# A change to a kernel

A Trainium2 kernel in Tile for eight cores. Each change is traced through the code before it is run; then its result is given, and at the end why.

## The inputs

From the reference program:

~~~python
D_MODEL = 1024
BATCH = 1
SEQ = 512
DEPTH = 2
GRID_W = 64
CTX_LEN = 256
CONV_WIDTH = 512
CONV_K = 31
N_HEADS = 8
QK_DIM = 64
V_DIM = 2 * QK_DIM
ATTN_WIDTH = N_HEADS * V_DIM
QK_COLS = N_HEADS * 2 * QK_DIM
D_FF = 4 * D_MODEL
ROPE_BASE = 10000.0
N_FREQ_AXIS = QK_DIM // 4
Q_BLOCK = 128
EPS = 1e-6
CONV_OFF = 0
Q_OFF = CONV_OFF + 2 * CONV_WIDTH
K_OFF = Q_OFF + QK_COLS
V_OFF = K_OFF + QK_COLS
GATE_OFF = V_OFF + ATTN_WIDTH
IN_COLS = GATE_OFF + 2 * D_MODEL
kernel_name = "hybrid_conformer_diffattn_dit_block"
_drawn_inputs = setup_float32
def setup_float32(seed: int = 0) -> dict:
    key = jax.random.key(0)
    ks = jax.random.split(key, 26)
    f = jnp.float32
    nrm = lambda k, shape, s: (jax.random.normal(k, shape, f) * s).astype(f)
    return {
        "x": nrm(ks[0], (BATCH, SEQ, D_MODEL), 1.0),
        "c": nrm(ks[1], (BATCH, D_MODEL), 1.0),
        "ctx": nrm(ks[2], (BATCH, CTX_LEN, D_MODEL), 1.0),
        "c_ctx": nrm(ks[3], (D_MODEL,), 1.0),
        "w_ada": nrm(ks[4], (DEPTH, D_MODEL, 6 * D_MODEL), 0.5 * D_MODEL ** -0.5),
        "b_ada": nrm(ks[5], (DEPTH, 6 * D_MODEL), 0.02),
        "norm1_g": 1.0 + nrm(ks[6], (DEPTH, D_MODEL), 0.02),
        "w_in": nrm(ks[7], (DEPTH, D_MODEL, IN_COLS), D_MODEL ** -0.5),
        "b_gate": nrm(ks[8], (DEPTH, 2 * D_MODEL), 0.02),
        "q_norm_g": 1.0 + nrm(ks[9], (DEPTH, QK_DIM), 0.02),
        "k_norm_g": 1.0 + nrm(ks[10], (DEPTH, QK_DIM), 0.02),
        "lam_q": nrm(ks[11], (DEPTH, 2, QK_DIM), 0.1),
        "lam_k": nrm(ks[12], (DEPTH, 2, QK_DIM), 0.1),
        "attn_norm_g": 1.0 + nrm(ks[13], (DEPTH, V_DIM), 0.02),
        "w_dw": nrm(ks[14], (DEPTH, CONV_K, CONV_WIDTH), CONV_K ** -0.5),
        "b_dw": nrm(ks[15], (DEPTH, CONV_WIDTH), 0.02),
        "conv_ln_g": 1.0 + nrm(ks[16], (DEPTH, CONV_WIDTH), 0.02),
        "conv_ln_b": nrm(ks[17], (DEPTH, CONV_WIDTH), 0.02),
        "w_conv_out": nrm(ks[18], (DEPTH, CONV_WIDTH, D_MODEL), CONV_WIDTH ** -0.5),
        "w_attn_out": nrm(ks[19], (DEPTH, ATTN_WIDTH, D_MODEL), ATTN_WIDTH ** -0.5),
        "w_out": nrm(ks[20], (DEPTH, D_MODEL, D_MODEL), D_MODEL ** -0.5),
        "norm2_g": 1.0 + nrm(ks[21], (DEPTH, D_MODEL), 0.02),
        "w_mlp1": nrm(ks[22], (DEPTH, D_MODEL, D_FF), D_MODEL ** -0.5),
        "w_mlp2": nrm(ks[23], (DEPTH, D_FF, D_MODEL), D_FF ** -0.5),
    }
def setup_float32(seed=0):
    import zlib
    import numpy as np
    out = dict(_drawn_inputs(seed))
    spreads = {}
    factors = {'norm1_g': 8.0,
     'b_gate': 8.0,
     'q_norm_g': 8.0,
     'k_norm_g': 8.0,
     'lam_q': 6.775,
     'lam_k': 5.47,
     'attn_norm_g': 8.0,
     'b_dw': 8.0,
     'conv_ln_g': 8.0,
     'conv_ln_b': 8.0,
     'norm2_g': 4.277}
    for name, (base, spread) in spreads.items():
        noise = np.random.default_rng([zlib.crc32(name.encode()), seed]).standard_normal(out[name].shape)
        drawn = base * np.exp(spread * noise) if base else spread * noise
        out[name] = __import__('jax').numpy.asarray(drawn.astype(out[name].dtype))
    for name, factor in factors.items():
        out[name] = (out[name] * factor).astype(out[name].dtype)
    return out
def setup_inputs():
    return {k: jnp.asarray(v).astype(jnp.bfloat16) for k, v in setup_float32(0).items()}
~~~

## The kernel

This version passes the check below. Parts that the changes do not touch are left out, as marked.

~~~python
import math
import numpy as np
import concourse.bass as bass
from concourse import mybir
from concourse.masks import make_identity
bf = mybir.dt.bfloat16
f32 = mybir.dt.float32
f32r = mybir.dt.float32r
i32 = mybir.dt.int32
AF = mybir.ActivationFunctionType
ALU = mybir.AluOpType
AX = mybir.AxisListType
GROUPS = [list(range(8))]
EPS = 1e-6
P = 128
MAGIC = float(0x5F3759DF)
def input_shard_spec():
    eight = ("core_a", "core_b", "hbm")
    return {
        "w_mlp1": (None, None, eight),
        "w_mlp2": (None, eight, None),
        "w_out": (None, None, eight),
# ... lines 23 to 30 left out
def _rope_tables():
    inv = 10000.0 ** (-np.arange(16, dtype=np.float64) / 16)
    t = np.arange(512)
    ang = np.concatenate([(t // 64)[:, None] * inv, (t % 64)[:, None] * inv], -1)
    c, s = np.cos(ang), np.sin(ang)
    tab = np.stack([np.concatenate([c, c], -1), np.concatenate([s, -s], -1)], 1)
    return tab.astype(np.float32)
def kernel(tc, ins, outs):
    nc = tc.nc
    pid = nc.partition_id()
    V, A, T, Gp, S = nc.vector, nc.scalar, nc.tensor, nc.gpsimd, nc.sync
    out = outs[0]
    cp = tc.alloc_tile_pool(name="cp", bufs=1)
    wp = tc.alloc_tile_pool(name="wp", bufs=1)
    wk = tc.alloc_tile_pool(name="wk", bufs=2)
    ps = tc.alloc_tile_pool(name="ps", bufs=2, space=bass.MemoryType.PSUM)
    pools = {}
    def big(name="big"):
        return ps.tile([P, 2, 512], f32, name=name, tag="big", bufs=2)
    def mm(shape, dt=f32, name="mm"):
        return ps.tile(shape, dt, name=name, tag="mm", bufs=2)
    def sm(shape, dt=f32, name="sm"):
        return ps.tile(shape, dt, name=name, tag="sm", bufs=2)
    def gather(dst, src, pat, stream, a2a=False):
        with tc.collective(replica_groups=GROUPS, shared_outs=[dst], sems=1, stream=stream) as cc:
            (recv,) = cc.sems
            kw = {"rearrange": pat} if a2a else {"repeat": pat}
            inc = cc.remote_dma_broadcast_einops(dst, src, remote_sem=recv, **kw)
            cc.wait_inc(recv, inc, acquire=[dst])
    def act(o, i, f, **k):
        return A.activation(o, i, f, **k)
    def tt(o, a, b, op, e=None):
        return (e or V).tensor_tensor(out=o, in0=a, in1=b, op=op)
    def ts(o, a, s1, s2, o1, o2, e=None):
        return (e or V).tensor_scalar(o, a, s1, s2, o1, o2)
    def stt(o, a, s, b, o1, o2):
        return V.scalar_tensor_tensor(out=o, in0=a, scalar=s, in1=b, op0=o1, op1=o2)
    def rsqrt(v, shape):
        y = wk.tile(shape, f32, name="nwy", tag="nwy", bufs=4)
        t = wk.tile(shape, f32, name="nwt", tag="nwt", bufs=4)
        ts(y[:].bitcast(i32), v.bitcast(i32), -0.5, MAGIC, ALU.mult, ALU.add)
        for _ in range(2):
            tt(t[:], y[:], y[:], ALU.mult)
            stt(t[:], t[:], -0.5, v, ALU.mult, ALU.mult)
            stt(y[:], t[:], 1.5, y[:], ALU.add, ALU.mult)
        return y
    free = dict(P=0.0, V=0.0, A=0.0, G=0.0, D=0.0)
    ev = {}
    stages = []
    def add(g, off=0.0, chained=True):
        a = next(g, None)
        if a is not None:
            stages.append([g, off, chained, 0.0, a])
    def place(t, ops):
        for o in ops:
            if isinstance(o, list):
                t = max(place(t, [q]) for q in o)
            elif o[0] == "X":
                t += o[1]
            else:
                s = max(t, free[o[0]])
                free[o[0]] = s + o[1]
                t = s + o[1] + 0.12
        return t
    def first(ops):
        return ops[0][0][0] if isinstance(ops[0], list) else ops[0][0]
    def run_all(until):
        while stages and not (until is not None and all(k in ev for k in until)):
            best = None
            for s in stages:
                needs, ops, _ = s[4]
                if any(k not in ev for k in needs):
                    continue
                t = max([s[3]] + [ev[k] for k in needs])
                t = max(t, free.get(first(ops), 0.0))
                if best is None or t + s[1] < best[0]:
                    best = (t + s[1], t, s)
            assert best is not None, [s[4] for s in stages]
            _, t, s = best
            needs, ops, sig = s[4]
            end = place(t, ops)
            print('ATOM', round(t,2), round(end,2), s[0].__name__, s[0].gi_yieldfrom.__name__ if s[0].gi_yieldfrom else '', ops, needs)
            if s[2]:
                s[3] = end
            for k in sig:
                ev[k] = end
            s[4] = next(s[0], None)
            if s[4] is None:
                stages.remove(s)
    rope_t = nc.inline_tensor(_rope_tables(), name="rope_t")
    cr = cp.tile([16, P], bf, name="cr")
    S.dma_start(cr[0:8, :], ins["c"][0].rearrange("(k p) -> k p", p=P))
    S.dma_start(cr[8:16, :], ins["c_ctx"].rearrange("(k p) -> k p", p=P))
    pre = tc.alloc_tile_pool(name="pre", bufs=1)
    wada_in = ins["w_ada"]
    wada_t = wp.tile([P, 8, 4, P], bf, name="wada_p", tag="ada0")
    wada_p = wada_t[:].rearrange("p k j n -> p (k j n)")[:, 0:2048].rearrange("p (k n) -> p k n", n=256)
    S.dma_start(wada_p, wada_in[0, :, bass.ds(pid * 256, 256)].rearrange("(k p) n -> p k n", p=P))
    xt = [pre.tile([P, 2, 1024], bf, name=f"xt{c}") for c in range(3)]
# ... lines 130 to 132 left out
    crn = cp.tile([24, P], bf, name="crn")
    S.dma_start(crn[0:8, :], ins["norm1_g"][0].rearrange("(k p) -> k p", p=P))
    S.dma_start(crn[8:24, :], ins["b_ada"][0, 0:2048].rearrange("(k p) -> k p", p=P))
    ropet = cp.tile([P, 4, 2, 64], f32, name="ropet")
    gb = cp.tile([P, 2, 2, 64], bf, name="gb")
    lqk = cp.tile([P, 2, 4, 64], bf, name="lqk")
# ... lines 139 to 144 left out
    def colsl(t, i, off):
        return t[i, :, bass.ds(pid * P + off, P)].rearrange("(k p) n -> p k n", p=P)
    W = [dict(), dict()]
    def hold(t):
        V.memset(t[0:1], 0.0)
    def alloc(i, nm, shape, pool=None):
        W[i][nm] = (pool or wp).tile(shape, bf, name=f"{nm}{i}", tag=nm if nm != "ada" else f"ada{i}", bufs=2 if nm in ("m1", "m2") else 1)
        return W[i][nm]
    rows = cp.tile([64, P], bf, name="rows")
    BASE = dict(n1=(0, 1), n2=(2, 1), ada=(4, 6), gate=(16, 2), an=(20, 1), bdw=(22, 1), lng=(24, 1), lnb=(26, 1), dw=(28, 15), dwl=(58, 1))
    def col(q, i, j=0):
        return BASE[q][0] + i * BASE[q][1] + j
    def load_rows():
        S.dma_start(rows[0:2, :], ins["norm1_g"][:, bass.ds(pid * P, P)])
        S.dma_start(rows[2:4, :], ins["norm2_g"][:, :])
        S.dma_start(rows[4:16, :], ins["b_ada"].rearrange("i (j d) -> (i j) d", j=6)[:, bass.ds(pid * P, P)])
        S.dma_start(rows[16:20, :], ins["b_gate"].rearrange("i (j d) -> (i j) d", j=2)[:, bass.ds(pid * P, P)])
        S.dma_start(rows[20:22, :], ins["attn_norm_g"][:, :])
        for n, nm in enumerate(("b_dw", "conv_ln_g", "conv_ln_b")):
            S.dma_start(
                rows[22 + 2 * n : 24 + 2 * n, :].rearrange("o (t c) -> o t c", t=2),
                ins[nm][:, :].unsqueeze(1).to_broadcast([2, 2, 64]),
            )
        for i in range(2):
            S.dma_start(
                rows[28 + 15 * i : 43 + 15 * i, :].rearrange("j (t c) -> j t c", t=2),
                ins["w_dw"][i, 0:30, :].rearrange("(j t) c -> j t c", t=2),
            )
        S.dma_start(rows[58:60, 0:64], ins["w_dw"][:, 30, :])
    ordered = tc.manual_schedule(engines={mybir.EngineType.PE, mybir.EngineType.Activation, mybir.EngineType.DVE})
    with ordered:
        ident = cp.tile([P, P], f32, name="ident")
        make_identity(nc, ident[:])
        identb = cp.tile([P, P], bf, name="identb")
        V.tensor_copy(identb[:], ident[:])
        warm = cp.tile([P, 1], f32, name="warm")
        V.memset(warm[:], 0.0)
        act(warm[:], warm[:], AF.Tanh)
        Gp.memset(rows[:], 0.0)
        onesb = cp.tile([P, 1], bf, name="onesb")
        Gp.memset(onesb[:], 1.0)
        mask2 = cp.tile([P, 2], bf, name="mask2")
        Gp.memset(mask2[:], 0.0)
        Gp.memset(mask2[0:64, 0:1], 1.0)
        Gp.memset(mask2[64:128, 1:2], 1.0)
        ones_r = cp.tile([P, P], f32r, name="ones_r")
        Gp.memset(ones_r[:].bitcast(f32), 1.0)
        oneth = cp.tile([P, 2, P], f32r, name="oneth")
# ... lines 193 to 195 left out
        zx = cp.tile([P, 544], bf, name="zx")
        Gp.memset(zx[:], 0.0)
        zc = cp.tile([P, 288], bf, name="zc")
        Gp.memset(zc[:], 0.0)
        i64b = cp.tile([P, 64], bf, name="i64b")
        Gp.tensor_copy(i64b[0:64, :], ident[0:64, 0:64])
        Gp.tensor_copy(i64b[64:128, :], ident[64:128, 64:128])
        cs = cp.tile([P, 8, 4], bf, name="cs")
        mrecv = cp.tile([P, 8, 2, 2], f32, name="mrecv")
        mod0 = cp.tile([P, 16, 2], f32, name="mod0")
        g1f = cp.tile([P, 8, 2], f32, name="g1f")
        def conditioning():
# ... lines 208 to 210 left out
            cT = cp.tile([P, 16], f32, name="cT")
            cth = cp.tile([P, 16], f32, name="cth")
            V.tensor_copy(cT[:], crp[:])
            act(cth[:], cT[:, 0:16], AF.Tanh, scale=0.5)
            ch = cp.tile([P, 16], f32, name="ch")
# ... lines 216 to 225 left out
            msend = cp.tile([P, 2, 2], f32, name="msend")
            mlo = cp.tile([P, 2, 2], f32, name="mlo")
# ... lines 228 to 233 left out
            for j in range(3):
                S.dma_start(tq[:, :, j * P : j * P + P], colsl(ins["w_in"], 0, 1024 + j * 1024))
            for j, nm in enumerate(("wq", "wk", "wv")):
                ev[nm] = free["D"] + 2.0 + 1.46 * (j + 1)
            free["D"] += 4.4
            direct(0, "conv")
            direct(0, "gate")
            load_rows()
            ev["rows"] = free["D"] + 4.0
            for nm in ("xo", "ada", "co", "ao", "wo"):
                direct(0, nm)
# ... lines 245 to 247 left out
            cN = cp.tile([P, 24], f32, name="cN")
# ... lines 249 to 251 left out
        wqr = pre.tile([P, 8, 384], f32r, name="wqr")
        hxr = pre.tile([P, 8, 768], f32r, name="hxr")
        hxb0 = wp.tile([P, 8, 768], bf, name="hxb0", tag="ada1")
        ssx = pre.tile([P, 3, 2], f32, name="ssx")
        dgx = {}
        def xstat(c):
            yield [f"xt{c}"], [[("A", 1.04), ("V", 1.14)]], [f"ss{c}"]
            junk = pre.tile([P, 1024], bf, name="junk", tag="junk", bufs=2)
            act(junk[:], xt[c][:, 0, :], AF.Square, accum_out=ssx[:, c, 0:1])
            junk2 = pre.tile([P, 1024], bf, name="junk2", tag="junk", bufs=2)
            V.scalar_tensor_tensor(out=junk2[:], in0=xt[c][:, 1, :], scalar=1.0, in1=xt[c][:, 1, :], op0=ALU.mult, op1=ALU.mult, accum_out=ssx[:, c, 1:2])
        def xscale(c0, n):
            m = 2 * n
            yield [f"ss{c0 + q}" for q in range(n)], [("V", 2.0 + 0.4 * n)], [f"dgx{c0 + q}" for q in range(n)]
            v = wk.tile([P, m], f32, name="v0", tag="v0")
            ts(v[:], ssx[:, c0 : c0 + n, :].rearrange("p c t -> p (c t)"), 1.0 / 1024, EPS, ALU.mult, ALU.add)
            r = rsqrt(v[:], [P, m])
            rh = wk.tile([P, m], bf, name="rh", tag="rh")
            rl = wk.tile([P, m], f32, name="rlo", tag="rlo")
            V.tensor_copy(rh[:], r[:])
            tt(rl[:], r[:], rh[:], ALU.subtract)
            for q in range(n):
                dgx[c0 + q] = pre.tile([P, 2, 2, P], bf, name=f"dgx{c0 + q}")
                for t in range(2):
                    V.tensor_scalar_mul(dgx[c0 + q][:, t, 0, :], identb[:], r[:, 2 * q + t : 2 * q + t + 1])
                    V.tensor_scalar_mul(dgx[c0 + q][:, t, 1, :], identb[:], rl[:, 2 * q + t : 2 * q + t + 1])
        def xturn(c):
            st = 1 if c == 2 else 0
            for k2 in range(4):
                yield ["mod0", f"dgx{c}"], [("P", 0.55), [("V", 0.45), ("A", 0.45)]], ([f"hx{c}"] if k2 == 3 else [])
                pt = mm([P, 2, 256], name="xp")
                for kk in range(2):
                    for t in range(2):
                        for q in range(2):
                            T.matmul(
                                pt[:, kk, t * P : t * P + P], xt[c][:, t, (2 * k2 + kk) * P : (2 * k2 + kk + 1) * P], dgx[c][:, t, q, :],
                                start=q == 0, stop=q == 1,
                            )
                for kk in range(2):
                    k = 2 * k2 + kk
                    o = hxr[:, k, c * 256 : c * 256 + 256]
                    if kk == 0:
                        V.tensor_scalar(o, pt[:, kk, :], g1f[:, k, st : st + 1], mod0[:, k, st : st + 1], ALU.mult, ALU.add)
                    else:
                        act(o, pt[:, kk, :], AF.Identity, scale=g1f[:, k, st : st + 1], bias=mod0[:, k, st : st + 1])
            yield [], [("G", 1.9)], [f"hxb{c}"]
            Gp.tensor_copy(hxb0[:, :, c * 256 : c * 256 + 256], hxr[:, :, c * 256 : c * 256 + 256].bitcast(f32))
        def convert_w():
            yield ["wq"], [("V", 0.65)], ["cq"]
            V.tensor_copy(wqr[:, :, 0:P], W[0]["qkv"][:, :, 0:P])
            yield ["wk"], [("V", 0.65)], ["ck"]
            V.tensor_copy(wqr[:, :, P : 2 * P], W[0]["qkv"][:, :, P : 2 * P])
            yield ["wv"], [("A", 0.95)], ["cv"]
            act(wqr[:, :, 2 * P : 3 * P], W[0]["qkv"][:, :, 2 * P : 3 * P], AF.Copy)
        lam_init = [0.8 - 0.6 * math.exp(-0.3 * i) for i in range(2)]
        nlam = cp.tile([P, 2], f32, name="nlam")
        pv = cp.tile([P, 64], f32, name="pv")
        def small_tables():
            yield ["rope"], [("G", 0.6), ("V", 0.35), ("A", 0.15), ("V", 0.8)], ["nlam"]
            lprod = wk.tile([P, 4, 64], f32, name="lprod", tag="ya", bufs=1)
            tt(lprod[:], lqk[:, 0], lqk[:, 1], ALU.mult, Gp)
            lsum = cp.tile([P, 4], f32, name="lsum")
            V.tensor_reduce(lsum[:], lprod[:], AX.X, ALU.add)
            act(lsum[:], lsum[:], AF.Exp)
            for i in range(2):
                tt(nlam[:, i : i + 1], lsum[:, 2 * i + 1 : 2 * i + 2], lsum[:, 2 * i : 2 * i + 1], ALU.subtract)
                V.tensor_scalar_add(nlam[:, i : i + 1], nlam[:, i : i + 1], -lam_init[i])
            yield ["rows"], [("P", 0.1), ("V", 0.15)], ["pv"]
            rowp = sm([P, 64], bf, name="rowp")
            T.transpose(rowp[:], rows[:], identb[0:64, 0:64])
            V.tensor_copy(pv[:], rowp[:])
        ctab, stab, gq, diag, attg, hb = [], [], [], [], [], []
        def rope_tables(i):
            yield ["rope"] + (["qk00", "qk01"] if i else []), [("G", 1.0)], (["g4"] if i == 0 else [])
            g4 = cp.tile([P, 2, 2, 64], f32, name=f"g4{i}")
            for c in range(2):
                Gp.tensor_scalar_mul(g4[:, 0, c, :], gb[:, i, 0, :], 0.125)
                Gp.tensor_copy(g4[:, 1, c, :], gb[:, i, 1, :])
            gq.append(g4)
            yield [], [("G", 5.5)], [f"tab{i}"]
            ct = cp.tile([P, 4, 4, 64], f32, name=f"ct{i}", tag="ct")
            sn = cp.tile([P, 4, 4, 64], f32, name=f"sn{i}", tag="sn")
            g4v = g4[:].rearrange("p a c e -> p (a c) e")
            for t in range(4):
                tt(ct[:, t], g4v, ropet[:, t, 0, :].unsqueeze(1).to_broadcast([P, 4, 64]), ALU.mult, Gp)
                tt(sn[:, t], g4v, ropet[:, t, 1, :].unsqueeze(1).to_broadcast([P, 4, 64]), ALU.mult, Gp)
            ctab.append(ct)
            stab.append(sn)
        def conv_tables(i):
            yield ["pv"], [("V", 0.4), [("V", 1.2), ("G", 3.3)]], [f"dg{i}"]
            hbt = cp.tile([P, 18], f32, name=f"hbt{i}")
            V.tensor_scalar_mul(hbt[:, 0:1], pv[:, col("lng", i) : col("lng", i) + 1], 0.5)
            V.tensor_scalar_mul(hbt[:, 1:2], pv[:, col("lnb", i) : col("lnb", i) + 1], 0.5)
            V.tensor_scalar_mul(hbt[:, 2:17], pv[:, col("dw", i) : col("dw", i) + 15], 0.5)
            V.tensor_scalar_mul(hbt[:, 17:18], pv[:, col("dwl", i) : col("dwl", i) + 1], 0.5)
            ag_ = cp.tile([P, 3], f32, name=f"attg{i}")
            V.tensor_scalar_mul(ag_[:, 0:1], pv[:, col("an", i) : col("an", i) + 1], 1.0 - lam_init[i])
            V.tensor_scalar_mul(ag_[:, 1:3], pv[:, col("gate", i) : col("gate", i) + 2], 0.5)
            dg = cp.tile([P, 16, 64], bf, name=f"dg{i}", tag="dg")
            for j in range(16):
                (V if j % 2 else Gp).tensor_scalar_mul(dg[:, j, :], i64b[:], hbt[:, 2 + j : 3 + j])
            diag.append(dg)
            attg.append(ag_)
            hb.append(hbt)
        modo = [cp.tile([P, 6, 2], f32, name=f"modo{i}") for i in range(2)]
        gxh = [cp.tile([P, 2], f32, name=f"gxh{i}") for i in range(2)]
        g2p = [cp.tile([P, 2], f32, name=f"g2p{i}") for i in range(2)]
        g1p = cp.tile([P, 2], f32, name="g1p")
        def own_mods(i, j0):
            for j in range(j0, 6, 2):
                yield [f"ada{i}{j + 1}", "pv"], [("P", 0.8), ("V", 0.4)], ([f"mods{i}"] if j == 4 else [])
                po = sm([P, 2, 4], name="po")
                for jj in range(2):
                    for k in range(8):
                        T.matmul(po[:, jj, :], W[i]["ada"][:, k, j + jj - j0, :], cs[:, k, :], start=k == 0, stop=k == 7)
                lo = wk.tile([P, 2, 2], f32, name="mlo2", tag="mlo2", bufs=2)
                tt(lo[:], po[:, :, 2:4], pv[:, col("ada", i, j) : col("ada", i, j) + 2].unsqueeze(2).to_broadcast([P, 2, 2]), ALU.add)
                tt(modo[i][:, j : j + 2, :], po[:, :, 0:2], lo[:], ALU.add)
            V.tensor_scalar_mul(gxh[i][:], modo[i][:, 2, :], 0.5)
            ts(g2p[i][:], modo[i][:, 4, :], 1.0, pv[:, col("n2", i) : col("n2", i) + 1], ALU.add, ALU.mult)
            if i == 1:
                ts(g1p[:], modo[i][:, 1, :], 1.0, pv[:, col("n1", i) : col("n1", i) + 1], ALU.add, ALU.mult)
        xown = cp.tile([P, 768], f32, name="xown0")
        xo = pre.tile([P, 6, P], bf, name="xo")
        xcur = {c: xown[:, c * 256 : c * 256 + 256] for c in range(3)}
        def own_x():
            yield ["xo"], [("P", 0.5), ("A", 0.8)], ["xown"]
            xop = mm([P, 768], bf, name="xop")
            for t in range(6):
                T.transpose(xop[:, t * P : t * P + P], xo[:, t, :], identb[:])
            act(xown[:], xop[:], AF.Copy)
# ... lines 383 to 409 left out
        def make(i, nm):
            shape, cost, f = parts(i, nm)
            t = None if shape is None else alloc(i, nm, shape, pools["mid"] if nm in ("m1", "m2") else None)
            return f(t)
        def direct(i, nm):
            cost = parts(i, nm)[1]
            for dst, src, key in make(i, nm):
                S.dma_start(dst, src)
                free["D"] += cost
                ev[key] = free["D"] + 2.0
        def paced(i, nm, need):
            cost = parts(i, nm)[1]
            yield need, [("D", cost), ("X", 2.0)], ["_ld"]
            ld = make(i, nm)
            for k, (dst, src, key) in enumerate(ld):
# ... lines 425 to 431 left out
                if k == len(ld) - 1 or nm == "ada":
                    ev[key] = free["D"] + 2.0
        def gtile(c, name):
            return pools["mid"].tile([P, 8, 256], bf, name=name, tag=f"gt{c}", bufs=2)
        SEND = [("X", 0.75), ("D", 1.46), ("X", 0.35)]
        TINY = [("X", 0.6), ("D", 0.03), ("X", 0.6)]
        def qkv(i, c, hx, w):
            need = ["cq", "ck", "cv", f"hx{c}", "tab0"] if i == 0 else ["qkvw1", f"hg1{c}", "tab1", "v0_5"]
            if c == 2 and i == 0:
                need = need[:-1] + ["g4"]
            yield need, [("P", 3.2), ("A", 0.48), ("V", 1.9 if c < 2 else 1.3), ("V", 1.5), ("V", 0.7)], []
            pq = big()
            w = w or W[i]["qkv"]
            for t in range(2):
                for k in range(8):
                    T.matmul(pq[:, t, 0:384], hx(k, t), w[:, k, :], start=k == 0, stop=k == 7)
            sq = wk.tile([P, 2, 256], f32, name="sq", tag="sq", bufs=1)
            act(sq[:], pq[:, :, 0:256], AF.Square)
            act(vt[:, 2 * c : 2 * c + 2, :], pq[:, :, 256:384], AF.Copy)
            qa = wk.tile([P, 2, 256], f32, name="qa", tag="qa", bufs=2)
            if c < 2:
                qb = wk.tile([P, 2, 256], f32, name="qb", tag="qb", bufs=1)
                ct = ctab[i][:, 2 * c : 2 * c + 2].rearrange("p t a e -> p t (a e)")
                sn = stab[i][:, 2 * c : 2 * c + 2].rearrange("p t a (h e) -> p t a h e", h=2)
                tt(qa[:], pq[:, :, 0:256], ct, ALU.mult)
                pv4 = pq[:, :, 0:256].rearrange("p t (a h e) -> p t a h e", h=2, e=32)
                qb4 = qb[:].rearrange("p t (a h e) -> p t a h e", h=2, e=32)
                for h in range(2):
                    tt(qb4[:, :, :, h, :], pv4[:, :, :, 1 - h, :], sn[:, :, :, 1 - h, :], ALU.mult)
                tt(qa[:], qa[:], qb[:], ALU.add, Gp)
            else:
                tt(qa[:], pq[:, :, 0:256], gq[i][:].rearrange("p a c e -> p (a c e)").unsqueeze(1).to_broadcast([P, 2, 256]), ALU.mult)
            ssq = wk.tile([P, 2, 4], f32, name="ssq", tag="ssq")
            V.tensor_reduce(ssq[:], sq[:].rearrange("p t (a e) -> p t a e", e=64), AX.X, ALU.add)
            v = wk.tile([P, 8], f32, name="vq", tag="vq")
            ts(v[:], ssq[:].rearrange("p t a -> p (t a)"), 1.0 / 64, EPS, ALU.mult, ALU.add)
            r = rsqrt(v[:], [P, 8])
            tt(
                qa[:].rearrange("p t (a e) -> p (t a) e", e=64),
                qa[:].rearrange("p t (a e) -> p (t a) e", e=64),
                r[:].unsqueeze(2).to_broadcast([P, 8, 64]), ALU.mult,
            )
            yield [], [("P", 1.0), ("A", 0.55)], [f"qk{i}{c}"]
            pt = mm([P, 2, 256], name="qkp")
            for t in range(2):
                for a in range(2):
                    T.transpose(pt[:, a, t * P : t * P + P], qa[:, t, a * P : a * P + P], ident[:])
            act(qT[:, c * 256 : c * 256 + 256], pt[:, 0, :], AF.Copy)
            act(kT[:, c * 256 : c * 256 + 256], pt[:, 1, :], AF.Copy)
        def attend(i, chunks, done):
            units = [(c, t) for c in chunks for t in range(2)]
            st = [dict() for _ in units]
            chs = {}
            key = lambda s, n: f"{s}{i}_{n}"
            def scores(n, cc):
                c, t = units[n]
# ... lines 488 to 491 left out
                sp = ps.tile([P, 1024], f32, name="sp", tag="big", bufs=2)
# ... lines 493 to 499 left out
            def soft(n, cc):
# ... lines 501 to 505 left out
                if cc == 0:
                    d["s2"] = wk.tile([P, 2], f32, name="s2", tag="s2", bufs=3)
                    d["nm"] = wk.tile([P, 2], f32, name="nm", tag="nm", bufs=3)
# ... lines 509 to 511 left out
                e = wk.tile([P, 768], bf, name=f"e{cc}", tag=f"e{cc}")
                act(e[:, 0 : nk * P], sp[:, 0 : nk * P], AF.Exp, bias=nm[:, cc : cc + 1], accum_out=d["s2"][:, cc : cc + 1])
                d["E"].append(e)
            def weight(n):
# ... lines 516 to 519 left out
                if t == 0:
                    chs[c] = dict(
                        rsv=wk.tile([P, 2], f32, name="rsv", tag="rsv"),
                        ssa=wk.tile([P, 2], f32, name="ssa", tag="ssa"),
                        osb=wk.tile([P, 2, P], f32, name="osb", tag="osb"),
                    )
                s2 = d["s2"]
                rs = wk.tile([P, 2], f32, name="rs", tag="rs", bufs=3)
                V.reciprocal(rs[:], s2[:])
                rat = wk.tile([P, 1], f32, name="rat", tag="rat", bufs=3)
                stt(rat[:], s2[:, 0:1], rs[:, 1:2], nlam[:, i : i + 1], ALU.mult, ALU.mult)
                w = wk.tile([P, 768], bf, name="w", tag="w")
# ... lines 532 to 534 left out
            def turn(n):
                c, t = units[n]
                d = st[n]
                nk = 6 if c < 2 else 2
                yield [key("w", n)], [("P", 0.07 * nk), ("A", 0.2 + 0.35 * nk / 6)], [key("t", n)]
                wtp = mm([P, 768], bf, name="wtp")
                for k in range(nk):
                    T.transpose(wtp[:, k * P : k * P + P], d["w"][:, k * P : k * P + P], identb[:])
                wt = wk.tile([P, 768], bf, name="wt", tag="wt")
                act(wt[:, 0 : nk * P], wtp[:, 0 : nk * P], AF.Copy)
                d["wt"] = wt
            def value(n):
                c, t = units[n]
                d = st[n]
                lo, nk = (0, 6) if c < 2 else (4, 2)
                yield [key("t", n)], [("P", 0.07 * nk), ("A", 0.55)], [key("v", n)]
                po = sm([P, P], name="po_att")
                for k in range(nk):
                    T.matmul(po[:], d["wt"][:, k * P : k * P + P], vt[:, lo + k, :], start=k == 0, stop=k == nk - 1)
                h = chs[c]
                act(h["osb"][:, t, :], po[:], AF.Copy, scale=h["rsv"][:, t : t + 1])
                junk = wk.tile([P, P], f32, name="junka", tag="junka", bufs=1)
                act(junk[:], po[:], AF.Square, scale=h["rsv"][:, t : t + 1], accum_out=h["ssa"][:, t : t + 1])
            def finish(c, n):
                yield [key("v", n)], [("V", 1.5), ("V", 0.4)], [key("f", n)]
                h = chs[c]
                v = wk.tile([P, 2], f32, name="va", tag="va")
                ts(v[:], h["ssa"][:], 1.0 / 128, EPS, ALU.mult, ALU.add)
                r = rsqrt(v[:], [P, 2])
                on = wk.tile([P, 2, P], bf, name="on", tag="on")
                for t in range(2):
                    V.tensor_scalar_mul(on[:, t, :], h["osb"][:, t, :], r[:, t : t + 1])
                h["on"] = on
            def ship(c, n):
                yield [key("f", n)], [("P", 0.15), ("A", 0.3)] + SEND, [f"ag{i}{c}"]
                op = mm([P, 256], bf, name="op")
                for t in range(2):
                    T.transpose(op[:, t * P : t * P + P], chs[c]["on"][:, t, :], identb[:])
                dst = wk.tile([P, 256], bf, name="atT", tag="atT", bufs=2)
                act(dst[:], op[:], AF.Copy, scale=attg[i][:, 0:1])
                ag = gtile(c, "ag")
                gather(ag[:], dst[:], "R p f -> S p R f", c)
                done[c] = ag
            N = len(units)
# ... lines 579 to 607 left out
        def conv_in(i, s0, n, hx, zp, off, need, key):
            yield need, [("P", 1.05 * n / 256), ("A", 0.2 + 0.2 * n / 256), ("V", 0.6 * n / 256)], [key]
            pc = mm([P, 512], name="pc")
            for k in range(8):
                T.matmul(pc[:, 0:n], W[i]["conv"][:, k, :], hx(k, s0, n), start=k == 0, stop=k == 7)
            th = wk.tile([64, 512], bf, name="cth_", tag="cth_", bufs=1)
            act(th[:, 0:n], pc[64:128, 0:n], AF.Tanh, scale=0.5)
            stt(zp[0:64, 16 + off : 16 + off + n], th[:, 0:n], 1.0, pc[0:64, 0:n], ALU.add, ALU.mult)
            V.tensor_copy(zp[64:128, 15 + off : 15 + off + n], zp[0:64, 16 + off : 16 + off + n])
        def conv_taps(i, zp, n, o, res, need, key):
# ... lines 618 to 626 left out
            zb = wk.tile([P, 2, 256], bf, name="zb", tag="zb")
# ... lines 628 to 631 left out
        def conv_norm(i, streams, need):
# ... lines 633 to 646 left out
            snd = wk.tile([P, 2 * nt], f32, name="snd", tag=f"snd{i}", bufs=1)
            V.tensor_copy(snd[:], pst[:, 0 : 2 * nt])
            rcv = wk.tile([P, 8, 2 * nt], f32, name="rcv", tag=f"rcv{i}", bufs=1)
            gather(rcv[:], snd[:], "R p f -> S p R f", "z")
            yield [], [("V", 2.6)], []
            tot = wk.tile([P, nt, 2], f32, name="tot", tag=f"tot{i}", bufs=1)
            V.tensor_reduce(tot[:].rearrange("p t q -> p (t q)"), rcv[:].rearrange("p r f -> p f r"), AX.X, ALU.add)
            V.tensor_scalar_mul(tot[:], tot[:], 1.0 / 512)
            msq = wk.tile([P, nt], f32, name="msq", tag=f"msq{i}", bufs=1)
            tt(msq[:], tot[:, :, 0], tot[:, :, 0], ALU.mult)
            v = wk.tile([P, nt], f32, name="vz", tag=f"vz{i}", bufs=1)
            stt(v[:], tot[:, :, 1], EPS, msq[:], ALU.add, ALU.subtract)
            r = rsqrt(v[:], [P, nt])
            rn = wk.tile([P, nt, 2], f32, name="rn", tag=f"rn{i}", bufs=1)
            V.tensor_copy(rn[:, :, 0], r[:])
            stt(rn[:, :, 1], tot[:, :, 0], -1.0, r[:], ALU.mult, ALU.mult)
            for n, (o, tb) in enumerate(blocks):
                yield [], [("G", 1.3)], [f"dgr{i}{n}"]
                dgr = wk.tile([P, 2, 2, P], f32r, name="dgr", tag="dgr", bufs=2)
# ... lines 666 to 677 left out
                th = wk.tile([P, P], f32, name="lth", tag="lth", bufs=1)
                u = wk.tile([P, P], f32, name="lu", tag="lu", bufs=1)
# ... lines 680 to 684 left out
            zg = pools["mid"].tile([P, 8, zw], bf, name="zg", tag="zg", bufs=1)
            gather(zg[:], zn[:, 0:zw], "R p f -> S p R f", "z")
            pools["zg"] = zg
        def gates(i, s0, n, hx, need, key):
            for j in range(2):
                yield need + [f"gate{i}", f"dg{i}"], [("P", 1.05 * n / 256), ("A", 0.2 + 0.2 * n / 256)], [key + str(j)]
                pg = mm([P, 512], name="pg")
                for k in range(8):
                    T.matmul(pg[:, 0:n], W[i]["gate"][:, k, j * P : j * P + P], hx(k, s0, n), start=k == 0, stop=k == 7)
                act(ga[:, j, s0 : s0 + n], pg[:, 0:n], AF.Tanh, scale=0.5, bias=attg[i][:, 1 + j : 2 + j])
        def yconv(i, o, n, h, s0, need, key):
            yield need + [f"zg{i}", f"co{i}"], [("P", 1.05 * n / 256), ("V", 0.35)], [key]
            zg = pools["zg"]
            py = mm([P, 256], name="py")
            rw = slice(h * 64, h * 64 + 64)
            for r in range(8):
                T.matmul(py[:, 0:n], W[i]["co"][rw, r, :], zg[rw, r, o : o + n], start=r == 0, stop=r == 7)
            stt(yc[:, s0 : s0 + n], ga[:, 0, s0 : s0 + n], 1.0, py[:, 0:n], ALU.add, ALU.mult)
        def stats_send(c, x):
            yield [], [("A", 0.35), ("P", 0.1), ("V", 0.1)] + TINY, []
            sq = wk.tile([P, 256], bf, name="nsq", tag="nsq", bufs=1)
            act(sq[:], x, AF.Square)
            pn = sm([P, 2], name="pn")
            for t in range(2):
                T.matmul(pn[:, t : t + 1], sq[:, t * P : t * P + P], onesb[:], start=True, stop=True)
            sn = wk.tile([P, 2], f32, name="sns", tag=f"sns{c}", bufs=2)
            V.tensor_copy(sn[:], pn[:])
            rc = wk.tile([P, 8, 2], f32, name="rc", tag=f"rc{c}", bufs=2)
            gather(rc[:], sn[:], "R p f -> S p R f", c)
            pools[f"rc{c}"] = rc
        def norm_send(c, x, gcol, scol, name, key):
            yield [], [("V", 2.2)], []
            rc = pools[f"rc{c}"]
            tot = wk.tile([P, 2], f32, name="ntot", tag="ntot")
            V.tensor_reduce(tot[:], rc[:].rearrange("p r f -> p f r"), AX.X, ALU.add)
            v = wk.tile([P, 2], f32, name="nv", tag="nv")
            ts(v[:], tot[:], 1.0 / 1024, EPS, ALU.mult, ALU.add)
            r = rsqrt(v[:], [P, 2])
            dg = wk.tile([P, 2, P], f32r, name="ndg", tag=f"ndg{c}", bufs=1)
            for t in range(2):
                V.tensor_scalar_mul(dg[:, t, :], ident[:], r[:, t : t + 1])
            yield [], [("P", 0.2), ("V", 0.7)] + SEND, [key]
            pb = mm([P, 256], name="npb")
            T.matmul(pb[:], ones_r[:], dg[:].rearrange("p t e -> p (t e)"), start=True, stop=True)
            h = wk.tile([P, 256], f32, name="nh", tag="nh", bufs=1)
            tt(h[:], x, pb[:], ALU.mult)
            hb_ = wk.tile([P, 256], bf, name="nhb", tag="nhb", bufs=2)
            ts(hb_[:], h[:], gcol, scol, ALU.mult, ALU.add)
            hg = gtile(c, name)
            gather(hg[:], hb_[:], "R p f -> S p R f", c)
            pools[f"hg{c}"] = hg
        def chain(i, c, ags):
# ... lines 737 to 743 left out
            ya = wk.tile([P, 256], f32, name="ya", tag="ya", bufs=1)
            stt(ya[:], ga[:, 1, c * 256 : c * 256 + 256], 1.0, py[:], ALU.add, ALU.mult)
            m = wk.tile([P, 256], bf, name="m", tag="m", bufs=2)
# ... lines 747 to 753 left out
            xn = wk.tile([P, 256], f32, name="xa", tag=f"xa{c}", bufs=1)
# ... lines 755 to 758 left out
            at = wk.tile([P, 4, 256], bf, name="at", tag=f"at{c}", bufs=1)
            for f2 in range(2):
# ... lines 761 to 767 left out
                rl = wk.tile([P, 2, 256], f32, name="rl", tag="rl", bufs=2)
# ... lines 769 to 775 left out
            for d4 in range(2):
                yield [f"m2{i}"], [("P", 2.1), [("A", 0.5), ("V", 0.6)]] + ([] if d4 == 0 else SEND), [f"pr{i}{c}{d4}"]
                if part is None:
                    part = pools["mid"].tile([P, 8, 256], bf, name="part", tag=f"part{min(c, 1)}", bufs=1)
# ... lines 780 to 796 left out
            xb = wk.tile([P, 256], f32, name="xb", tag=f"xb{c}", bufs=1)
# ... lines 798 to 805 left out
            else:
# ... lines 807 to 810 left out
                fo = wk.tile([P, 2, P], bf, name="fo", tag="on")
                V.tensor_copy(fo[:], pf[:])
                fg = pools["mid"].tile([P, 2, 8, P], bf, name="fg", tag=f"gt{c}", bufs=2)
                gather(fg[:], fo[:], "R p t c -> S p t R c", c)
                S.dma_start(out[0, c * 256 : c * 256 + 256, :].rearrange("(t p) d -> p t d", p=P), fg[:].rearrange("p t r c -> p t (r c)"))
        qT = cp.tile([P, 768], f32r, name="qT")
        kT = cp.tile([P, 768], f32r, name="kT")
        vt = cp.tile([P, 6, P], bf, name="vt")
        z1 = cp.tile([P, 384], f32, name="z1")
        zn = cp.tile([P, 384], bf, name="zn")
        ga = cp.tile([P, 2, 768], bf, name="ga")
        yc = cp.tile([P, 768], f32, name="yc")
        hx0 = lambda k, s0, n: hxb0[:, k, s0 : s0 + n]
        hx1 = lambda k, s0, n: hxg[s0 // 256][:, k, :]
        hxg = {}
# ... lines 826 to 836 left out
        for c in (2, 0, 1):
            add(qkv(0, c, lambda k, t, c=c: hxr[:, k, c * 256 + t * P : c * 256 + t * P + P], wqr), 0.3)
# ... lines 839 to 842 left out
        pools["mid"] = tc.alloc_tile_pool(name="mid", bufs=1, reuse_waits="tile")
# ... lines 844 to 852 left out
        add(own_mods(0, 2), 1.5)
        def alias(need, keys):
            yield need, [("X", 0.0)], keys
        for c, o, n, h, s0, ab in ((0, 0, 256, 0, 0, "ab"), (1, 0, 256, 1, 256, "ab"), (2, 256, 128, 0, 512, "a"), (2, 256, 128, 1, 640, "b")):
# ... lines 857 to 866 left out
        def loads1():
            for nm, need in (
                ("qkv", ["m20", "cq", "ck", "cv"]), ("conv", ["ci0x", "ci0c"]), ("ada", ["g0x1", "g0c1", "ci0x", "ci0c"]), ("gate", ["g0x1", "g0c1"]),
                ("m1", []), ("m2", []), ("co", ["yc00a", "yc01a", "yc02a", "yc02b"]), ("ao", ["mg00", "mg01", "mg02"]), ("wo", ["wout00", "wout01", "wout02"]),
            ):
                yield from paced(1, nm, need)
        add(loads1(), 0.3)
        def rope1():
            yield ["tp0x"], [("X", 0.0)], []
            yield from rope_tables(1)
        add(rope1(), 0.5)
        def late():
            yield ["tp0x", "tp0c", "zg0"], [("X", 0.0)], []
            yield from conv_tables(1)
            yield from own_mods(1, 0)
        add(late(), 0.5)
        ags1, zbs1 = {}, []
        for c in (0, 1, 2):
            add(qkv(1, c, lambda k, t, c=c: hxg[c][:, k, t * P : t * P + P], None), 0.2)
        for c in (0, 1):
            add(conv_in(1, c * 256, 256, hx1, zx, c * 256, ["conv1", f"hg1{c}", "tp0x"], f"ci1{c}"), 0.5)
            add(gates(1, c * 256, 256, hx1, [f"hg1{c}", "yc00a", "yc01a", f"mg0{c}"], f"ga1{c}"), 1.0)
        add(conv_taps(1, zx, 256, 0, zbs1, ["ci10", "ci11"], "tp1"), 0.5)
        add(conv_norm(1, zbs1, ["tp1"]), 0.2)
# ... lines 891 to 900 left out
~~~

## The check

Each version is built for the chip and then run in the instruction-level simulator with its race detector on. The run must end, and the outputs must be finite and agree with the reference within bounds. A version can fail by a data race, a semaphore race, a deadlock, NaN or inf, wrong values, a read of memory that it has not written, or a refusal by the build. The simulator fills memory that was never written with NaN and refuses most reads of bytes that still belong to an earlier tile. Tile gives a tile its slot at its first write; tiles of one tag take their slots in the order in which the code first writes them, while other ready work may be reordered; a deadlock over slots is found when the kernel is built.

## Change 1, to the kernel above

~~~diff
--- before.py
+++ after.py
@@ -50,7 +50,7 @@
     def mm(shape, dt=f32, name="mm"):
         return ps.tile(shape, dt, name=name, tag="mm", bufs=2)
     def sm(shape, dt=f32, name="sm"):
-        return ps.tile(shape, dt, name=name, tag="sm", bufs=2)
+        return ps.tile(shape, dt, name=name, tag="sm", bufs=1)
     def gather(dst, src, pat, stream, a2a=False):
         with tc.collective(replica_groups=GROUPS, shared_outs=[dst], sems=1, stream=stream) as cc:
             (recv,) = cc.sems
@@ -77,21 +77,28 @@
     free = dict(P=0.0, V=0.0, A=0.0, G=0.0, D=0.0)
     ev = {}
     stages = []
+    warming = []
+    wz = cp.tile([P, 512], bf, name="wz")
+    def keep_warm(n):
+        d = ps.tile([P, 512], f32, name="dum", tag="dum", bufs=1)
+        for _ in range(n):
+            T.matmul(d[:], wz[:, 0:P], wz[:], start=True, stop=True)
     def add(g, off=0.0, chained=True):
         a = next(g, None)
         if a is not None:
             stages.append([g, off, chained, 0.0, a])
-    def place(t, ops):
+    def place(t, ops, fr):
         for o in ops:
             if isinstance(o, list):
-                t = max(place(t, [q]) for q in o)
+                t = max(place(t, [q], fr) for q in o)
             elif o[0] == "X":
                 t += o[1]
             else:
-                s = max(t, free[o[0]])
-                free[o[0]] = s + o[1]
+                s = max(t, fr[o[0]])
+                fr[o[0]] = s + o[1]
                 t = s + o[1] + 0.12
         return t
+    idle = dict.fromkeys(free, 0.0)
     def first(ops):
         return ops[0][0][0] if isinstance(ops[0], list) else ops[0][0]
     def run_all(until):
@@ -102,14 +109,16 @@
                 if any(k not in ev for k in needs):
                     continue
                 t = max([s[3]] + [ev[k] for k in needs])
-                t = max(t, free.get(first(ops), 0.0))
-                if best is None or t + s[1] < best[0]:
-                    best = (t + s[1], t, s)
+                score = place(t, ops, dict(free)) - place(0.0, ops, dict(idle)) + s[1]
+                if best is None or score < best[0]:
+                    best = (score, t, s)
             assert best is not None, [s[4] for s in stages]
             _, t, s = best
             needs, ops, sig = s[4]
-            end = place(t, ops)
-            print('ATOM', round(t,2), round(end,2), s[0].__name__, s[0].gi_yieldfrom.__name__ if s[0].gi_yieldfrom else '', ops, needs)
+            gap = t - free["P"]
+            if gap > 0.5 and first(ops) == "P" and warming:
+                keep_warm(min(12, int(gap * 0.65 / 0.27)))
+            end = place(t, ops, free)
             if s[2]:
                 s[3] = end
             for k in sig:
@@ -180,6 +189,7 @@
         warm = cp.tile([P, 1], f32, name="warm")
         V.memset(warm[:], 0.0)
         act(warm[:], warm[:], AF.Tanh)
+        V.memset(wz[:], 0.0)
         Gp.memset(rows[:], 0.0)
         onesb = cp.tile([P, 1], bf, name="onesb")
         Gp.memset(onesb[:], 1.0)
@@ -236,6 +246,8 @@
             for j, nm in enumerate(("wq", "wk", "wv")):
                 ev[nm] = free["D"] + 2.0 + 1.46 * (j + 1)
             free["D"] += 4.4
+            warming.append(True)
+            keep_warm(14)
             direct(0, "conv")
             direct(0, "gate")
             load_rows()
@@ -278,7 +290,7 @@
         def xturn(c):
             st = 1 if c == 2 else 0
             for k2 in range(4):
-                yield ["mod0", f"dgx{c}"], [("P", 0.55), [("V", 0.45), ("A", 0.45)]], ([f"hx{c}"] if k2 == 3 else [])
+                yield ["mod0", f"dgx{c}"], [("P", 1.1), [("V", 0.35), ("A", 0.6)]], ([f"hx{c}"] if k2 == 3 else [])
                 pt = mm([P, 2, 256], name="xp")
                 for kk in range(2):
                     for t in range(2):
@@ -290,7 +302,7 @@
                 for kk in range(2):
                     k = 2 * k2 + kk
                     o = hxr[:, k, c * 256 : c * 256 + 256]
-                    if kk == 0:
+                    if k % 3 == 0:
                         V.tensor_scalar(o, pt[:, kk, :], g1f[:, k, st : st + 1], mod0[:, k, st : st + 1], ALU.mult, ALU.add)
                     else:
                         act(o, pt[:, kk, :], AF.Identity, scale=g1f[:, k, st : st + 1], bias=mod0[:, k, st : st + 1])
@@ -435,49 +447,52 @@
             return pools["mid"].tile([P, 8, 256], bf, name=name, tag=f"gt{c}", bufs=2)
         SEND = [("X", 0.75), ("D", 1.46), ("X", 0.35)]
         TINY = [("X", 0.6), ("D", 0.03), ("X", 0.6)]
-        def qkv(i, c, hx, w):
-            need = ["cq", "ck", "cv", f"hx{c}", "tab0"] if i == 0 else ["qkvw1", f"hg1{c}", "tab1", "v0_5"]
-            if c == 2 and i == 0:
-                need = need[:-1] + ["g4"]
-            yield need, [("P", 3.2), ("A", 0.48), ("V", 1.9 if c < 2 else 1.3), ("V", 1.5), ("V", 0.7)], []
-            pq = big()
-            w = w or W[i]["qkv"]
-            for t in range(2):
-                for k in range(8):
-                    T.matmul(pq[:, t, 0:384], hx(k, t), w[:, k, :], start=k == 0, stop=k == 7)
-            sq = wk.tile([P, 2, 256], f32, name="sq", tag="sq", bufs=1)
-            act(sq[:], pq[:, :, 0:256], AF.Square)
-            act(vt[:, 2 * c : 2 * c + 2, :], pq[:, :, 256:384], AF.Copy)
-            qa = wk.tile([P, 2, 256], f32, name="qa", tag="qa", bufs=2)
-            if c < 2:
-                qb = wk.tile([P, 2, 256], f32, name="qb", tag="qb", bufs=1)
-                ct = ctab[i][:, 2 * c : 2 * c + 2].rearrange("p t a e -> p t (a e)")
-                sn = stab[i][:, 2 * c : 2 * c + 2].rearrange("p t a (h e) -> p t a h e", h=2)
-                tt(qa[:], pq[:, :, 0:256], ct, ALU.mult)
-                pv4 = pq[:, :, 0:256].rearrange("p t (a h e) -> p t a h e", h=2, e=32)
-                qb4 = qb[:].rearrange("p t (a h e) -> p t a h e", h=2, e=32)
-                for h in range(2):
-                    tt(qb4[:, :, :, h, :], pv4[:, :, :, 1 - h, :], sn[:, :, :, 1 - h, :], ALU.mult)
-                tt(qa[:], qa[:], qb[:], ALU.add, Gp)
-            else:
-                tt(qa[:], pq[:, :, 0:256], gq[i][:].rearrange("p a c e -> p (a c e)").unsqueeze(1).to_broadcast([P, 2, 256]), ALU.mult)
-            ssq = wk.tile([P, 2, 4], f32, name="ssq", tag="ssq")
-            V.tensor_reduce(ssq[:], sq[:].rearrange("p t (a e) -> p t a e", e=64), AX.X, ALU.add)
-            v = wk.tile([P, 8], f32, name="vq", tag="vq")
-            ts(v[:], ssq[:].rearrange("p t a -> p (t a)"), 1.0 / 64, EPS, ALU.mult, ALU.add)
-            r = rsqrt(v[:], [P, 8])
-            tt(
-                qa[:].rearrange("p t (a e) -> p (t a) e", e=64),
-                qa[:].rearrange("p t (a e) -> p (t a) e", e=64),
-                r[:].unsqueeze(2).to_broadcast([P, 8, 64]), ALU.mult,
-            )
-            yield [], [("P", 1.0), ("A", 0.55)], [f"qk{i}{c}"]
-            pt = mm([P, 2, 256], name="qkp")
-            for t in range(2):
-                for a in range(2):
-                    T.transpose(pt[:, a, t * P : t * P + P], qa[:, t, a * P : a * P + P], ident[:])
-            act(qT[:, c * 256 : c * 256 + 256], pt[:, 0, :], AF.Copy)
-            act(kT[:, c * 256 : c * 256 + 256], pt[:, 1, :], AF.Copy)
+        def qkv(i, cs_, hx, w):
+            n = len(cs_)
+            ssq = wk.tile([P, n, 2, 4], f32, name="ssq", tag=f"ssq{n}")
+            qas = {}
+            for m, c in enumerate(cs_):
+                need = ["cq", "ck", "cv", f"hx{c}", "tab0"] if i == 0 else ["qkvw1", f"hg1{c}", "tab1", "v0_5"]
+                if c == 2 and i == 0:
+                    need = need[:-1] + ["g4"]
+                yield need, [("P", 3.2), ("A", 0.48), ("V", 1.9 if c < 2 else 1.3)], []
+                pq = big()
+                wt_ = w or W[i]["qkv"]
+                for t in range(2):
+                    for k in range(8):
+                        T.matmul(pq[:, t, 0:384], hx(c, k, t), wt_[:, k, :], start=k == 0, stop=k == 7)
+                sq = wk.tile([P, 2, 256], f32, name="sq", tag="sq", bufs=1)
+                act(sq[:], pq[:, :, 0:256], AF.Square)
+                qa = qas[c] = wk.tile([P, 2, 256], f32, name="qa", tag=f"qa{c % 2}", bufs=1)
+                if c < 2:
+                    qb = wk.tile([P, 2, 256], f32, name="qb", tag="qb", bufs=1)
+                    ct = ctab[i][:, 2 * c : 2 * c + 2].rearrange("p t a e -> p t (a e)")
+                    sn = stab[i][:, 2 * c : 2 * c + 2].rearrange("p t a (h e) -> p t a h e", h=2)
+                    tt(qa[:], pq[:, :, 0:256], ct, ALU.mult)
+                    pv4 = pq[:, :, 0:256].rearrange("p t (a h e) -> p t a h e", h=2, e=32)
+                    qb4 = qb[:].rearrange("p t (a h e) -> p t a h e", h=2, e=32)
+                    for h in range(2):
+                        tt(qb4[:, :, :, h, :], pv4[:, :, :, 1 - h, :], sn[:, :, :, 1 - h, :], ALU.mult)
+                    tt(qa[:], qa[:], qb[:], ALU.add, Gp)
+                else:
+                    tt(qa[:], pq[:, :, 0:256], gq[i][:].rearrange("p a c e -> p (a c e)").unsqueeze(1).to_broadcast([P, 2, 256]), ALU.mult)
+                V.tensor_reduce(ssq[:, m], sq[:].rearrange("p t (a e) -> p t a e", e=64), AX.X, ALU.add)
+                act(vt[:, 2 * c : 2 * c + 2, :], pq[:, :, 256:384], AF.Copy)
+            yield [], [("V", 1.7), ("V", 0.7 * n)], []
+            v = wk.tile([P, 8 * n], f32, name="vq", tag=f"vq{n}")
+            ts(v[:], ssq[:].rearrange("p n t a -> p (n t a)"), 1.0 / 64, EPS, ALU.mult, ALU.add)
+            r = rsqrt(v[:], [P, 8 * n])
+            for m, c in enumerate(cs_):
+                q4 = qas[c][:].rearrange("p t (a e) -> p (t a) e", e=64)
+                tt(q4, q4, r[:, 8 * m : 8 * m + 8].unsqueeze(2).to_broadcast([P, 8, 64]), ALU.mult)
+            for m, c in enumerate(cs_):
+                yield [], [("P", 1.0), ("A", 0.55)], [f"qk{i}{c}"]
+                pt = mm([P, 2, 256], name="qkp")
+                for t in range(2):
+                    for a in range(2):
+                        T.transpose(pt[:, a, t * P : t * P + P], qas[c][:, t, a * P : a * P + P], ident[:])
+                act(qT[:, c * 256 : c * 256 + 256], pt[:, 0, :], AF.Copy)
+                act(kT[:, c * 256 : c * 256 + 256], pt[:, 1, :], AF.Copy)
         def attend(i, chunks, done):
             units = [(c, t) for c in chunks for t in range(2)]
             st = [dict() for _ in units]
@@ -553,7 +568,7 @@
                     T.matmul(po[:], d["wt"][:, k * P : k * P + P], vt[:, lo + k, :], start=k == 0, stop=k == nk - 1)
                 h = chs[c]
                 act(h["osb"][:, t, :], po[:], AF.Copy, scale=h["rsv"][:, t : t + 1])
-                junk = wk.tile([P, P], f32, name="junka", tag="junka", bufs=1)
+                junk = wk.tile([P, P], f32, name="junka", tag="lth", bufs=1)
                 act(junk[:], po[:], AF.Square, scale=h["rsv"][:, t : t + 1], accum_out=h["ssa"][:, t : t + 1])
             def finish(c, n):
                 yield [key("v", n)], [("V", 1.5), ("V", 0.4)], [key("f", n)]
@@ -726,7 +741,7 @@
             yield [], [("P", 0.2), ("V", 0.7)] + SEND, [key]
             pb = mm([P, 256], name="npb")
             T.matmul(pb[:], ones_r[:], dg[:].rearrange("p t e -> p (t e)"), start=True, stop=True)
-            h = wk.tile([P, 256], f32, name="nh", tag="nh", bufs=1)
+            h = wk.tile([P, 256], f32, name="nh", tag="ya", bufs=1)
             tt(h[:], x, pb[:], ALU.mult)
             hb_ = wk.tile([P, 256], bf, name="nhb", tag="nhb", bufs=2)
             ts(hb_[:], h[:], gcol, scol, ALU.mult, ALU.add)
@@ -834,8 +849,8 @@
         add(convert_w())
         add(rope_tables(0), -1.0)
         add(small_tables())
-        for c in (2, 0, 1):
-            add(qkv(0, c, lambda k, t, c=c: hxr[:, k, c * 256 + t * P : c * 256 + t * P + P], wqr), 0.3)
+        for c in ((2,), (0, 1)):
+            add(qkv(0, c, lambda c, k, t: hxr[:, k, c * 256 + t * P : c * 256 + t * P + P], wqr), 0.3)
         add(own_x(), 2.0)
         add(conv_tables(0), 1.0)
         run_all({"qk00", "qk01", "qk02", "xown", "hxb0", "hxb1", "hxb2"})
@@ -881,8 +896,8 @@
             yield from own_mods(1, 0)
         add(late(), 0.5)
         ags1, zbs1 = {}, []
-        for c in (0, 1, 2):
-            add(qkv(1, c, lambda k, t, c=c: hxg[c][:, k, t * P : t * P + P], None), 0.2)
+        for c in ((0, 1), (2,)):
+            add(qkv(1, c, lambda c, k, t: hxg[c][:, k, t * P : t * P + P], None), 0.2)
         for c in (0, 1):
             add(conv_in(1, c * 256, 256, hx1, zx, c * 256, ["conv1", f"hg1{c}", "tp0x"], f"ci1{c}"), 0.5)
             add(gates(1, c * 256, 256, hx1, [f"hg1{c}", "yc00a", "yc01a", f"mg0{c}"], f"ga1{c}"), 1.0)
~~~

### Trace

1. Hunks in order.
   - `sm` goes from two PSUM slots to one.
   - `wz` (cp, bf16 [128,512], 1 KiB), `warming` and `keep_warm` are new. `keep_warm` uses PSUM tag `dum`, one slot.
   - `place` takes a clock dict, and `run_all` scores by delay over an idle machine. The print goes, and dummy matmuls may precede an atom.
   - `wz` gets a memset on DVE, and `conditioning` calls `keep_warm(14)`.
   - `xturn` has new costs and splits on `k % 3`.
   - `qkv` takes a tuple of chunks. The new tags are `ssq{n}`, `vq{n}` and `qa{c % 2}` with bufs=1.
   - `junka` moves to tag `lth`, and `nh` moves to tag `ya`.
   - The calls become `((2,), (0, 1))` for layer 0 and `((0, 1), (2,))` for layer 1.

2. PSUM banks. `big` is [P,2,512] f32, 4096 bytes, so 2 banks times 2 slots is 4. `mm` takes 2, `sm` 1 and `dum` 1. The total is 8, and the Trainium skill's PSUM page gives 8 banks per partition. It fits exactly, as before (4+2+2).

3. Does one `sm` slot lock anything? In `value`, `po` is written by PE and read by two ACT instructions of the same atom. In `stats_send`, `pn` is written and copied in one atom. `own_mods` has one `po` per trip, with both reads in that trip. `rowp` is transposed and copied at once. In each, the last reader precedes the next `sm` writer in code. The `sm` uses in `conditioning` and `conv_norm` are partly left out and are not guessed.

4. Dummy matmuls. `V.memset(wz[:], 0.0)` is traced before `conditioning` and before any `run_all`, so the operand is written. The operands are a bf16 [128,128] stationary and a [128,512] moving one, and the output is 512 fp32, one bank. Every matmul has `start=True`. Can they clear another group's written-bits? No: `dum` owns its bank. A second `dum` tile waits only on PE work that is already ahead of it.

5. `place` and `idle`. The trial uses `dict(free)`, the ideal uses `dict(idle)`, and the real placement passes `free`. The nested call passes `fr`. `gap` is computed from `t` before placement and is at least a number for every stage. These lines are sound Python, but they change the order in which atoms are emitted, and `manual_schedule` holds PE, ACT and DVE to that order.

6. `xturn`. k=0,3,6 go to DVE and the other five to ACT. For k2=0, k=0 is on DVE and k=1 on ACT. For k2=2, k=4 and k=5 are both on ACT. For k2=3, k=6 is on DVE and k=7 on ACT. Every k is written once. Two readers of one bank on two engines existed before, and Tile serializes same-bank pairs.

7. `qkv` shapes. For n=2, `ssq` is [P,2,2,4] and its flattening is 16 wide. `v` and `r` are [P,16], and the slices 0:8 and 8:16 match m=0 and m=1 in (n t a) order. For n=1 the slice is 0:8. `ssq` is called at `add`, but its slot comes at the first `tensor_reduce`. `nwy`/`nwt` grow to the larger shape. All of `ssq` is written before `ts` reads it.

8. Space. `wz` adds 1024 bytes. `qa0`+`qa1` are 2048 each, equal to two old `qa` slots. `junka` (512) and `nh` (1024) vanish, assuming `wk` rounding as before. `ssq`/`vq` add small amounts. Growth is near zero.

9. Tags `lth` and `ya`. `junk` is written by one ACT instruction and never read, so it is released at once. `nh` is written by `tt` and read by the `ts` two lines later on DVE. Can `nh` meet a live `ya`? The `ya` tile in `chain` feeds `m`; the lines after are left out, so only the adjacent use shows. The `lth` readers in `conv_norm` are also left out.

10. Tag `qa0`. Chunk 2 gives `c % 2 == 0` and chunk 0 gives 0, so both use the single slot of `qa0`. Previously each chunk's multiply by `r` was in the same atom as the first write of `qa`. Now a `yield [], [("V", 1.7), ...]` stands between them. For the tuple (2,), atom one writes qa of chunk 2, atom two multiplies it in place on DVE, and atom three transposes it on PE. Only then is the slot free.

11. What if the first atom of (0, 1) is emitted between atoms one and two of (2,)? DVE would reach `tt(qa[:], pq[:, :, 0:256], ct, ALU.mult)` for chunk 0 and wait for the slot. The slot's release needs chunk 2's `tt(q4, q4, ...)`, which stands later on the same ordered DVE stream. That is a closed cycle. Nothing in `needs` names `qk02`: chunk 0 asks for `cq, ck, cv, hx0, tab0` only.

12. Does the score choose that order? Let chunk 2's atom start at t. Its end is t+3.2+.12+.48+.12+1.3+.12 = t+5.34, so atom two scores about t+5.34+0.3. Chunk 0's atom can start on PE at t+3.2 and scores t+3.2+0.3 if `hx0` and `tab0` lie before that time. The ACT and DVE queues are then ready when its PE part ends at t+6.4. The chunk 0 atom is therefore chosen first whenever its inputs are ready before about t+5.3.

13. Are they ready? The `xturn` atoms cost 1.1 on PE and end 1.94 after they start. If three chains share PE, the round takes 3.3 and twelve atoms take 13.2. From `mod0` at 0, `hx2` is about 11.8, `hx0` about 12.9 and `hx1` about 14.0, if the chains start together. Chunk 2's atom then runs from 13.2, and chunk 0's inputs are ready before it. `tab0` is 6.5 of GpSimd work after `rope` with offset -1.0, so it probably ends before then. The offsets of the `xturn` stages are in left-out lines. A strong preference for chunk 2 could delay `hx0` past 5.3 after t and avoid the cycle.

14. Layer 1 has the mirrored hazard: chunk 2 first writes `qa0` while chunk 0's `qa` waits for chunk 1 and the joint norm. It needs `hg12` and `v0_5`. If `hg12` lands between `hg10` and the norm atom, the same cycle closes; if it comes well before or after, it does not. `chain` is partly left out.

15. Weighing. Banks, shapes, indices, dummy operands and the moved tags close. The open place is the single `qa0` slot held across a yield, with no event that keeps the other tuple out and a score that favours PE-first interleaving. The expected failure is a slot deadlock found at the build. The hidden stage offsets leave a real chance that the emitted order avoids it.

Verdict before the run: it deadlocks (chance of passing: 44 in 100).

### Result

The version deadlocked.

~~~text
concourse.bass_interp.DeadlockException: Deadlock detected!
Tile ct1_845 (needed by I-847, InstTensorTensor from kernel.py::63) is waiting for a slot of tag 'ct' of pool 'cp' (bufs=1); all of that tag's slots are held by ct0_351.
Tile sn1_846 (needed by I-848, InstTensorTensor from kernel.py::63) is waiting for a slot of tag 'sn' of pool 'cp' (bufs=1); all of that tag's slots are held by sn0_352.
Tile qa_591 (needed by I-593, InstTensorTensor from kernel.py::63) is waiting for a slot of tag 'qa0' of pool 'wk' (bufs=1); all of that tag's slots are held by qa_568.
If the tiles on a line above must be live at the same time, raise bufs= for their tag or give some of them another tag.
Core 0, ins I-594, InstTensorTensor from kernel.py::63 deadlocked waiting for instruction I-593, InstTensorTensor from kernel.py::63 to start in instruction I-594
Core 0, ins I-595, InstTensorTensor from kernel.py::63 deadlocked waiting for instruction I-594, InstTensorTensor from kernel.py::63 to start in instruction I-595
Core 0, ins I-597, InstTensorReduce from kernel.py::479 deadlocked waiting for instruction I-595, InstTensorTensor from kernel.py::63 to start in instruction I-597
Core 0, ins I-598, InstActivation from kernel.py::61 deadlocked waiting for instruction I-593, InstTensorTensor from kernel.py::63 to complete in instruction I-598
Core 0, ins I-598, InstActivation from kernel.py::61 deadlocked waiting for instruction I-595, InstTensorTensor from kernel.py::63 to complete in instruction I-598
Core 0, ins I-598, InstActivation from kernel.py::61 deadlocked waiting
~~~

## Trying a fix

Step 11 found this fault: qa_591, needed by I-593 on tag 'qa0' (bufs=1), waits for qa_568. The ct1 and sn1 waits follow from unfinished layer 0 readers. An event must order the tuples; step 14's layer 1 case gets one too. Another slot would cost 2 KiB.

~~~diff
--- before.py
+++ after.py
@@ -456,4 +456,6 @@
                 if c == 2 and i == 0:
                     need = need[:-1] + ["g4"]
+                if c == 2 * i:
+                    need = need + [f"qk{i}{2 - c}"]
                 yield need, [("P", 3.2), ("A", 0.48), ("V", 1.9 if c < 2 else 1.3)], []
                 pq = big()
~~~

Chunk 0 of layer 0 now waits for qk02, and chunk 2 of layer 1 for qk10. Each event follows the last transpose of the earlier qa0 tile, so its readers stand ahead of the next first write. Neither event needs the stage it holds back, and no space is added. The emitted order changes, and the single sm slot in the left-out parts of conv_norm and conditioning could hide a second fault. Chance of passing: 73 in 100.

The patched version passed the check.

The run confirms that the patched version builds and passes, though it was not run on a chip. The patch cures the `qa0` cycle and keeps the joint norm. It gives up overlap: chunk 0's matmuls in layer 0, and chunk 1 behind them, wait for chunk 2's transposes. Chunk 2 of layer 1 waits likewise. The layer 1 event was not tested alone. A slot of its own for chunk 2 would also break the `qa0` wait.

## Why change 1 failed

On an engine held to written order, a tile's first write may not stand ahead of an instruction that the release of its slot depends on. Here the last uses of chunk 2's `qa` are transposes on PE, and they depend on the multiply that stands behind the first write on DVE. The ordering comes from `manual_schedule`, and the slot rule from the check. In the passing kernel, the first write of `qa` and the multiply by `r` shared one atom, so no other chunk's atom could come between them on DVE. Tag `qa` also had two slots.

On a chip. The build stops while the instructions are being ordered, so no program exists and nothing reaches a chip.

The trace in hindsight. The forecast was right. Steps 10 and 11 decided it, and step 12 gave the reason for the order. Recounted, 5.34 for chunk 2's first atom, the scores t+3.5 and t+5.64, and 1.94 for an `xturn` atom all hold.

Step 13 rested on left-out `xturn` offsets and an assumed common start. The message settles that the interleaving occurs in layer 0. The layer 1 mirror of step 14 was never seen to fail: the build stopped before it could show, and the patched version orders it by `qk10`.

The patched version keeps the `sm`, `dum`, `lth` and `ya` lines and passes. That supports steps 2 to 4 and 9, including the uses of `sm`, `lth` and `ya` in left-out lines.

To carry over. When a change splits an atom so that a tile stays live across a yield, list every tile of its tag. For each one, check that an event or a spare slot keeps its first write, on an engine held to written order, from waiting for a release that depends on work placed behind it.
